# A change to a kernel

A Trainium2 kernel in raw Bass. Each change is traced through the code before it is run; then its result is given, and at the end why.

## The inputs

From the reference program:

~~~python
D_MODEL = 1024
BATCH = 1
SEQ = 512
DEPTH = 1
N_META = 16
BLOCK_Q = 128
A_HEADS = 8
A_HEAD_DIM = 64
A_WIDTH = A_HEADS * A_HEAD_DIM
IDX_HEADS = 8
IDX_DIM = 64
TOPK_MAX = 256
B_HEADS = 8
B_NOPE = 64
B_ROPE = 32
B_V = 64
B_WIDTH = B_HEADS * B_V
Q_LORA = 256
KV_LORA = 128
ROPE_THETA = 10000.0
REL_BUCKETS = 32
REL_MAX_DIST = 128
D_MIX = A_WIDTH + B_WIDTH
IN_SPLITS = (
    A_WIDTH,
    A_WIDTH,
    A_WIDTH,
    A_WIDTH,
    IDX_HEADS * IDX_DIM,
    IDX_DIM,
    IDX_HEADS,
    Q_LORA,
    KV_LORA,
    B_ROPE,
    B_WIDTH,
)
D_IN = sum(IN_SPLITS)
IN_OFFSETS = tuple(int(v) for v in np.cumsum(IN_SPLITS)[:-1])
ALPHA = (2.0 * DEPTH) ** 0.25
BETA = (8.0 * DEPTH) ** -0.25
LN_EPS = 1e-5
RMS_EPS = 1e-6
NEG = float(np.finfo(np.float32).min)
kernel_name = "hymba_dsa_mla_deepnorm"
_drawn_inputs = setup_inputs
def setup_inputs(seed: int = 0) -> dict:
    key = jax.random.key(seed)
    ks = jax.random.split(key, 16)
    f32 = jnp.float32
    nrm = lambda k, shape: jax.random.normal(k, shape, dtype=f32)
    return {
        "x": nrm(ks[0], (BATCH, SEQ, D_MODEL)),
        "meta_tokens": nrm(ks[1], (N_META, D_MODEL)),
        "ln_emb_g": 1.0 + 0.02 * nrm(ks[2], (D_MODEL,)),
        "ln_emb_b": 0.02 * nrm(ks[3], (D_MODEL,)),
        "w_in": nrm(ks[4], (DEPTH, D_MODEL, D_IN)) * D_MODEL ** -0.5,
        "w_uq": nrm(ks[5], (DEPTH, Q_LORA, B_HEADS * (B_NOPE + B_ROPE))) * Q_LORA ** -0.5,
        "q_norm_g": 1.0 + 0.02 * nrm(ks[6], (DEPTH, Q_LORA)),
        "w_ukv": nrm(ks[7], (DEPTH, KV_LORA, B_HEADS * (B_NOPE + B_V))) * KV_LORA ** -0.5,
        "kv_norm_g": 1.0 + 0.02 * nrm(ks[8], (DEPTH, KV_LORA)),
        "rel_bias": 0.2 * nrm(ks[9], (REL_BUCKETS, A_HEADS)),
        "w_out": nrm(ks[10], (DEPTH, D_MIX, D_MODEL)) * (D_MIX ** -0.5) * BETA,
        "ln_post_g": 1.0 + 0.02 * nrm(ks[11], (DEPTH, D_MODEL)),
        "ln_post_b": 0.02 * nrm(ks[12], (DEPTH, D_MODEL)),
    }
def setup_inputs(seed=0):
    import zlib
    import numpy as np
    out = dict(_drawn_inputs(seed))
    spreads = {}
    factors = {'ln_emb_g': 2.732,
     'ln_emb_b': 2.824,
     'q_norm_g': 8.0,
     'kv_norm_g': 8.0,
     'rel_bias': 8.0,
     'ln_post_g': 2.829,
     'ln_post_b': 2.887}
    for name, (base, spread) in spreads.items():
        noise = np.random.default_rng([zlib.crc32(name.encode()), seed]).standard_normal(out[name].shape)
        drawn = base * np.exp(spread * noise) if base else spread * noise
        out[name] = __import__('jax').numpy.asarray(drawn.astype(out[name].dtype))
    for name, factor in factors.items():
        out[name] = (out[name] * factor).astype(out[name].dtype)
    return out
~~~

## The kernel

This version passes the check below. Parts that the changes do not touch are left out, as marked.

~~~python
import math
from contextlib import ExitStack
import concourse.bass as bass
import concourse.mybir as mybir
import numpy as np
F32 = mybir.dt.float32
F32R = mybir.dt.float32r
BF16 = mybir.dt.bfloat16
ALU = mybir.AluOpType
ACT = mybir.ActivationFunctionType
AX_X = mybir.AxisListType.X
P = 128
D = 1024
DC = D // P
META = 16
NQ = 512
T = META + NQ
QT = NQ // P
TILES = [(4, META), (0, P), (1, P), (2, P), (3, P)]
CUT = (512, 512, 512, 320)
HIGH_BY_DVE = (2, 4, 6)
HEADS = 8
HD = 64
PAIRS = HEADS // 2
ROPE = 32
QL = 256
KVL = 128
TOPK = 128
PICKED = TOPK - META
ROUNDS = PICKED // 8
BUCKETS = 32
ALPHA = 2.0 ** 0.25
LN_EPS = 1e-5
RMS_EPS = 1e-6
SCALE_A = HD ** -0.5
SCALE_B = (HD + ROPE) ** -0.5
SCALE_W = HEADS ** -0.5
MASKED = -float(2.0 ** 100)
FUTURE = -1e38
TAKEN = -3.4e38
QA, KA, VA, GA, QI, KI, WI, CQ, CKV, KPE, GB = 0, 512, 1024, 1536, 2048, 2560, 2624, 2632, 2888, 3016, 3048
CHUNKS = [(128 * j, min(128, T - 128 * j)) for j in range(5)]
NK = [META + 128 * (i + 1) for i in range(QT)]
POFF = [0, 144, 416, 816]
PW = 1344
SOFF = [800, 0, 1024, 272]
UNITS = [[3, 1, 0], [2]]
CO = [0, 512, 912, 1184, 1328]
IOFF = [896, 1024, 512, 0]
IW = 1280
VECW = 656
RING = 4
RAW = 3
BLOCKS = ([("cq", 0), ("cq", 1), ("ckv", 0), ("kpe", 0), ("ki", 0)] + [("qi", p) for p in range(PAIRS)]
          + [("gate", c) for c in range(DC)] + [("uqpe", 0), ("uv", 0), ("uqk", 1)])
BLOCKS += [("va", 0), ("va", 1), ("va", 2), ("va", 3), ("uqk", 3)]
for _p in range(PAIRS):
    BLOCKS += [("qa", _p), ("ka", _p)]
BLOCKS += [("out", g) for g in range(8)]
WIDE = {("cq", 0), ("ckv", 0), ("va", 0), ("va", 2)}
EXTRA = [("out", 4), ("out", 5)]
NB = {b: n for n, b in enumerate(BLOCKS)}
UP = [(("uv", 0), 4), (("uqk", 1), 0), (("uqk", 1), 3), (("uqk", 3), 0)]
SLOT, PREV = [], []
_pos, _owner = 0, {}
for _b in BLOCKS:
    if _b in WIDE and _pos % 2:
        _pos += 1
    if _b in EXTRA:
        SLOT.append(RING + EXTRA.index(_b))
        PREV.append(None)
        continue
    SLOT.append(_pos % RING)
    PREV.append(_owner.get(_pos % RING))
    _owner[_pos % RING] = len(SLOT) - 1
    _pos += 1
LOW_BY_DVE = [n >= NB["qa", 1] and b not in (("out", 1), ("out", 3)) for n, b in enumerate(BLOCKS)]
def last_reader(b):
    kind, n = BLOCKS[b]
    return {"cq": ("cq", 0, 4), "ckv": ("ckv", 0, 4), "kpe": ("ckv", 0, 4), "ki": ("ki", 0, 1),
            "uqpe": ("qpe", 1, 1), "uv": ("kn", 0, 1), "uqk": ("kn", 2 if n == 1 else 3, 1), "va": ("va", n // 2, 4),
            "ka": ("ka", n, 1), "out": ("out", n, 3)}.get(kind, (kind, n, 0))
def schedule():
    order, loaded = [], [0]
    def need(block, extra=0):
        while loaded[0] < len(BLOCKS) and (loaded[0] <= NB[block] or extra):
            prev = PREV[loaded[0]]
            if (prev is not None and ("J",) + last_reader(prev) not in order
                    or BLOCKS[loaded[0]] in EXTRA and ("S", 2 * HEADS - 1) not in order):
                assert loaded[0] > NB[block], (block, BLOCKS[prev])
                break
            extra -= loaded[0] > NB[block]
            order.append(("W", loaded[0]))
            loaded[0] += 1
    def job(kind, n=0, m=0, extra=1):
        block = {"cq": ("cq", 1), "ckv": ("kpe", 0), "ki": ("ki", 0), "qpe": ("uqpe", 0), "uv": ("uv", 0),
                 "qn": UP[n % PAIRS][0], "kn": UP[n % PAIRS][0], "va": ("va", 2 * n + 1)}.get(kind, (kind, n))
        need(block)
        order.append(("J", kind, n, m))
        need(block, extra)
    for t in range(5):
        job("cq", 0, t)
    for t in range(5):
        job("ckv", 0, t)
    order.append(("RMS",))
    job("ki", 0, 0)
    job("ki", 0, 1)
    job("qi", 0)
    job("qi", 1)
    order.append(("LOW", 0))
    job("gate", 0)
    order.append(("LOW", 1))
    rounds = list(range(ROUNDS))
    for h in range(HEADS):
        order.append(("I", h))
        if h in (2, 4):
            job("gate", h // 2)
        if h in (1, 3):
            job("qi", h // 2 + 2)
        if h % 2:
            order.append(("RES", h // 2))
    for c in range(3, DC):
        job("gate", c)
        order.append(("TOPK", rounds.pop(0)))
        if c % 2:
            order.append(("TOPK", rounds.pop(0)))
    for g in range(2):
        job("qpe", g, 0)
        job("qpe", g, 1)
    order.append(("TOPK", rounds.pop(0)))
    for t in range(5):
        job("uv", 0, t)
    order.append(("ZERO",))
    job("qn", 0)
    job("kn", 0, 0)
    job("kn", 0, 1)
    va = [(g, t) for g in range(2) for t in range(5)]
    outs = [(g, t) for g in range(4) for t in range(QT)]
    for g in range(2 * HEADS):
        p = (g % HEADS) // 2
        more = p + 1 < PAIRS
        if g < HEADS:
            jobs = [("va", *va.pop(0)) for _ in range((2, 1, 1, 1, 2, 1, 2, 0)[g])]
            if g % 2 and more:
                jobs = [("qn", p + 1)] + jobs + [("kn", p + 1, 0), ("kn", p + 1, 1)]
            if g == HEADS - 1:
                jobs = [("qa", 0), ("ka", 0, 0), ("ka", 0, 1)]
        elif more:
            jobs = [("ka", p + 1, 0), ("ka", p + 1, 1)] if g % 2 else [("qa", p + 1)]
        else:
            jobs = [("out", *outs.pop(0)) for _ in range(6)]
        order += [("S", g), ("X", g)]
        values = [("PV", g - 2)] if g >= 2 else []
        if g < HEADS - 1:
            order += [("R", g)]
            if g == 0:
                order.append(("TOPK", rounds.pop(0)))
            if jobs[0][0] == "qn":
                job(*jobs.pop(0), extra=0)
            order += values
        elif not more:
            order += values
            job(*jobs.pop(0), extra=0)
            order += [("R", g)]
        else:
            order += [("R", g)]
        if g == HEADS - 1:
            order.append(("BIAS",))
        for j in jobs:
            job(*j, extra=int(j[0] == "out"))
        if HEADS - 1 <= g and more:
            order += values
        if g:
            order.append(("TP", g - 1))
        need(BLOCKS[0], 2)
        if g < HEADS and rounds:
            order.append(("TOPK", rounds.pop(0)))
        if g == HEADS - 3:
            assert not rounds
            order.append(("MASK",))
        if g == 2 * HEADS - 3:
            order += [("MIX", c) for c in (4, 5, 6, 7)]
        if g == 2 * HEADS - 2:
            order += [("MIX", 0), ("MIX", 1)]
    order += [("PV", 2 * HEADS - 2), ("TP", 2 * HEADS - 1), ("MIX", 2)]
    while outs:
        job("out", *outs.pop(0))
    order.append(("PV", 2 * HEADS - 1))
    need(("out", 5))
    order += [("EARLY", 0), ("EARLY", 1), ("MIX", 3)]
    for t in range(QT):
        job("out", 4, t)
        job("out", 5, t)
        order.append(("LNA", t))
        if t:
            order.append(("LNC", t - 1))
        job("out", 6, t)
        job("out", 7, t)
        order.append(("LNB", t))
    order.append(("LNC", QT - 1))
    return order
ORDER = schedule()
JOBS = [s[1:] for s in ORDER if s[0] == "J"]
NJ = {j: n for n, j in enumerate(JOBS)}
EMPTY = {"cq": (1, 0), "ckv": (1, 0), "ki": (2, 2), "qi": (2, 2), "gate": (1, 0), "qpe": (0, 1), "uv": (1, 0),
         "qn": (1, 1), "kn": (1, 1), "va": (1, 0), "qa": (2, 2), "ka": (4, 4), "out": (0, 1)}
BY_ACT, BY_DVE = [0], [0]
for _j in JOBS:
    BY_ACT.append(BY_ACT[-1] + EMPTY[_j[0]][0])
    BY_DVE.append(BY_DVE[-1] + EMPTY[_j[0]][1])
BLOCK_OF = {"cq": lambda n, m: [("cq", 0), ("cq", 1)], "ckv": lambda n, m: [("ckv", 0), ("kpe", 0)],
            "ki": lambda n, m: [("ki", 0)], "qpe": lambda n, m: [("uqpe", 0)], "uv": lambda n, m: [("uv", 0)],
            "qn": lambda n, m: [UP[n][0]], "kn": lambda n, m: [UP[n][0]],
            "va": lambda n, m: [("va", 2 * n), ("va", 2 * n + 1)]}
MIXED = [s[1] for s in ORDER if s[0] == "MIX"]
LAST_JOB = [NJ[last_reader(_b)] for _b in range(len(BLOCKS))]
LAST_IN_JOB = max(n for n, j in enumerate(JOBS) if j[0] != "out")
TOPK_OPS = 2 * QT
def build(nc, x, meta, ln_emb_g, ln_emb_b, rel_bias, ln_post_g, ln_post_b, weights, gains, onehot, cos_t,
          sin_t, out):
    bias_dram = nc.dram_tensor("bias_by_distance", (HEADS, P, VECW), F32, kind="Internal").ap()
    ctx = ExitStack()
    with ctx:
        def sb(name, shape, dt=F32, into=None):
            return (into or ctx).enter_context(nc.sbuf_tensor(name, shape, dt))
        def sem(name):
            return ctx.enter_context(nc.semaphore(name))
        res = sb("res", [P, QT, D])
        hh = sb("hh", [P, DC, T], F32R)
        hl = sb("hl", [P, DC, T], F32R)
        raw = sb("raw", [P, RAW, DC, P])
        wh = sb("wh", [P, DC, RING * P], F32R)
        wl = sb("wl", [P, DC, RING * P], F32R)
        pr = sb("pr", [P, 2, PW])
        pt = sb("pt", [P, 2, PW])
# ... lines 236 to 290 left out
        ps_s = ctx.enter_context(nc.psum_tensor("ps_s", [P, 1536], F32))
        ps_t = ctx.enter_context(nc.psum_tensor("ps_t", [P, 1024], F32))
        ps_o = ctx.enter_context(nc.psum_tensor("ps_o", [P, 512], F32))
        ps_j = ctx.enter_context(nc.psum_tensor("ps_j", [P, 2, 512], F32))
# ... lines 295 to 326 left out
        job_mm = sem("job_mm")
        job_act = sem("job_act")
        job_dve = sem("job_dve")
        rope_t = sem("rope_t")
# ... lines 331 to 358 left out
        def hbank(c):
            return (ps_s[:, 512:1024], ps_o[:, :], ps_t[:, 512:1024], ps_j[:, 1, :])[c % 4]
        def lbank(k):
            return (ps_s if k % 2 == 0 else ps_t)[:, 0:T]
        def cells(buf, b):
            kind = BLOCKS[b][0]
            rows = {"uv": 7, "uqk": 6 if BLOCKS[b][1] == 1 else 3}.get(kind, DC)
            cols = {"kpe": 72, "ki": HD}.get(kind, P)
            return buf[:, 0:rows, 0:cols]
        def raw_of(b):
            return cells(raw[:, b % RAW, :, :], b)
        def ring_of(high, b):
            buf, slot = (wh if high else wl), SLOT[b]
            if slot >= RING:
                buf, slot = (wxh if high else wxl), slot - RING
            return cells(buf[:, :, slot * P:slot * P + P], b)
        def low_made(eng, b):
            eng.wait_ge(w_low, LOW_BY_DVE[:b + 1].count(False))
            if any(LOW_BY_DVE[:b + 1]):
                eng.wait_ge(w_low_dve, LOW_BY_DVE[:b + 1].count(True))
        def slot_free(eng, b):
            if PREV[b] is not None:
                eng.wait_ge(job_mm, LAST_JOB[PREV[b]] + 1)
            if SLOT[b] >= RING:
                eng.wait_ge(s_neg, 4 * HEADS)
        def low_part(eng, b, done):
            eng.wait_ge(w_high, b + 1)
            slot_free(eng, b)
            eng.tensor_tensor(ring_of(False, b), raw_of(b), ring_of(True, b).bitcast(F32),
                              ALU.subtract).then_inc(done, 1)
        def high_part(act, b):
            act.wait_ge(raw_in[b % RAW], 16 * (b // RAW + 1))
            slot_free(act, b)
            act.activation(ring_of(True, b), raw_of(b), ACT.Copy).then_inc(w_high, 1)
        def q_free(act, kind, n):
            if kind == "qi" and n >= 2:
                act.wait_ge(i_mm, 3 * (2 * n - 2))
            if kind == "qa":
                act.wait_ge(i_mm, 3 * HEADS)
                if n >= 2:
                    act.wait_ge(s_mm, 2 * (HEADS + 2 * n - 2))
        def k_free(act, n):
            if n:
                act.wait_ge(s_mm, 2 * (HEADS + 2 * n))
            else:
                act.wait_ge(s_mm, 2 * HEADS)
                act.wait_ge(job_mm, NJ["kn", PAIRS - 1, 1] + 1)
                act.wait_ge(rope_t, 2)
                act.wait_ge(low_dve, 5)
                act.wait_ge(qpe_in, 32 * PAIRS)
        block = ctx.enter_context(nc.Block())
        @block.sync
        def _(sp):
# ... lines 412 to 416 left out
            sp.dma_start(oh_sb, onehot).then_inc(oh_in, 16)
            for b in range(len(BLOCKS)):
                if b >= RAW:
                    low_made(sp, b - RAW)
# ... lines 421 to 440 left out
        def _(pool):
# ... lines 442 to 455 left out
            for stage, *arg in ORDER:
                if stage == "W":
                    if not LOW_BY_DVE[arg[0]]:
                        low_part(pool, arg[0], w_low)
                elif stage == "RES":
# ... lines 461 to 470 left out
                elif stage == "R":
                    g = arg[0]
                    k = g % 2
                    for n, i in enumerate(UNITS[0] + UNITS[1]):
                        a = pr[:, k, POFF[i]:POFF[i] + NK[i]]
                        if n in (0, 3):
# ... lines 477 to 487 left out
        def _(act):
            def spread_bias(h):
                src = bass.AP(bias_dram.tensor, h * P * VECW, [[VECW - 1, P], [1, T]])
                act.dma_start(bias[:, h, :], src).then_inc(bias_in[h], 16)
# ... lines 492 to 504 left out
            for c in range(DC):
# ... lines 506 to 508 left out
                act.activation(tmp[:, c % 2, :], hbank(c), ACT.Identity, bias=bcol[:, c:c + 1],
                               scale=gcol[:, c:c + 1]).then_inc(h_aff, 1)
                if c not in HIGH_BY_DVE:
                    act.wait_ge(h_aff, c + 1)
                    act.activation(hh[:, c, META:T], tmp[:, c % 2, :], ACT.Copy).then_inc(h_high_act, 1)
# ... lines 514 to 520 left out
            for stage, *arg in ORDER:
# ... lines 522 to 524 left out
                elif stage == "J":
# ... lines 526 to 530 left out
                    if kind == "cq":
                        r = CHUNKS[m][1]
                        act.activation(low[0:r, m, 0:QL], bank[0:r, 0:QL], ACT.Copy).then_inc(job_act, 1)
                    elif kind == "ckv":
                        r = CHUNKS[m][1]
                        act.activation(low[0:r, m, QL:QL + 200], bank[0:r, 0:200], ACT.Copy).then_inc(job_act, 1)
                    elif kind == "ki":
                        for v in range(2):
                            act.activation(ki[HD * v:HD * v + HD, v, 264 * m:264 * m + 264], bank[0:HD, 0:264],
                                           ACT.Copy).then_inc(job_act, 1)
                    elif kind in ("qi", "qa"):
                        q_free(act, kind, n)
                        for e in range(2):
                            act.activation(qs[0:HD, n % 2, e, :], bank[HD * e:HD * e + HD, :], ACT.Copy,
                                           scale=SCALE_A).then_inc(job_act, 1)
                    elif kind == "gate":
                        if n == 0:
                            act.wait_ge(vec_out, 16)
                        act.activation(mix[:, n, :], bank, ACT.Silu).then_inc(job_act, 1)
                    elif kind == "uv":
                        r = CHUNKS[m][1]
                        act.activation(v_b[0:r, m, :], bank[0:r, :], ACT.Copy).then_inc(job_act, 1)
                    elif kind == "qn":
                        act.wait_ge(rope_t, n // 2 + 1)
                        if n:
                            act.wait_ge(s_mm, 4 * n)
                        for e in range(2):
                            r = 32 * ((2 * n + e) % 4)
                            act.dma_start(q_b[HD:HD + 32, e, :], qpe[r:r + 32, n // 2, :]).then_inc(qpe_in, 16)
                        act.activation(q_b[0:HD, 0, :], bank[0:HD, :], ACT.Copy).then_inc(job_act, 1)
                    elif kind == "kn":
                        if n:
                            act.wait_ge(s_mm, 4 * n)
                        act.activation(k_b[0:HD, 0, 264 * m:264 * m + 264], bank[0:HD, 0:264],
                                       ACT.Copy).then_inc(job_act, 1)
                    elif kind == "va":
                        r = CHUNKS[m][1]
                        if n == 0 and m == 0:
                            act.wait_ge(i_mm, 3 * HEADS)
                            act.wait_ge(i_add, 4)
                        act.activation(v_a[0:r, m, 256 * n:256 * n + 256], bank[0:r, 0:256],
                                       ACT.Copy).then_inc(job_act, 1)
                    elif kind == "ka":
                        k_free(act, n)
                        for e in range(2):
                            for v in range(2):
                                act.activation(ks[HD * v:HD * v + HD, e, v, 264 * m:264 * m + 264],
                                               bank[HD * e:HD * e + HD, 0:264], ACT.Copy).then_inc(job_act, 1)
                elif stage == "BIAS":
                    act.wait_ge(vec_out, 16)
# ... lines 581 to 586 left out
                elif stage == "RMS":
                    act.wait_ge(ssq, 10)
                    for k, n in enumerate((QL, KVL)):
                        act.activation(rq[:, k, :], sq[:, k, :], ACT.Sqrt, bias=eps_rms[:, 0:1],
                                       scale=1.0 / n).then_inc(root, 1)
# ... lines 592 to 605 left out
                elif stage == "I":
                    h = arg[0]
                    for u in range(3):
                        act.wait_ge(i_mm, 3 * h + u + 1)
                        if h >= 2:
                            act.wait_ge(i_add, 4 * (h - 1))
                        elif h == 0 and u == 0:
                            act.wait_ge(low_t, 4)
                        w = (512, 512, 256)[u]
                        act.activation(pr[:, h % 2, 512 * u:512 * u + w], ps_s[:, 512 * u:512 * u + w],
                                       ACT.Relu).then_inc(i_relu, 1)
                elif stage == "X":
                    g = arg[0]
                    k = g % 2
                    if HEADS <= g < 2 * HEADS - 1:
                        spread_bias(g - HEADS + 1)
                    for n, i in enumerate(UNITS[0] + UNITS[1]):
                        act.wait_ge(s_neg, 2 * g + (1 if n < 3 else 2))
                        if n == 0 and 2 <= g <= HEADS:
                            act.wait_ge(t_mm, 3 * (g - 1))
                        if n == 0 and g >= 2:
                            act.wait_ge(r_done, 2 * (g - 1))
                        if n == 0 and g < 2:
                            act.wait_ge(i_add, 4 * HEADS)
                        dst = pr[:, k, POFF[i]:POFF[i] + NK[i]]
# ... lines 631 to 660 left out
        def _(dve):
            dve.memset(eps_ln[:, :], LN_EPS).then_inc(eps, 1)
            dve.memset(eps_rms[:, :], RMS_EPS).then_inc(eps, 1)
            dve.wait_ge(eps, 2)
            for n in range(6):
                if n < 5:
                    t, r = TILES[n]
                    src = x_meta if t == 4 else res[:, t, :]
                    dve.wait_ge(x_in[t], 16)
                    dve.bn_stats(st[0:r, t, 0, :], src[0:r, 0:512]).then_inc(bn_s, 1)
                    dve.bn_stats(st[0:r, t, 1, :], src[0:r, 512:1024]).then_inc(bn_s, 1)
                if n:
                    u, q = TILES[n - 1]
                    dve.wait_ge(root, n)
                    dve.reciprocal(rstd[0:q, u:u + 1], rstd[0:q, u:u + 1]).then_inc(shift, 1)
                if n < 5:
                    dve.wait_ge(bn_s, 2 * n + 2)
                    dve.bn_aggr(mv[0:r, t, :], st[0:r, t, :, :].rearrange("p a b -> p (a b)")).then_inc(stats, 1)
                if n:
                    dve.wait_ge(shift, 2 * n - 1)
                    dve.scalar_tensor_tensor(out=nmr[0:q, u:u + 1], in0=mv[0:q, u, 0:1], scalar=-1.0,
                                             in1=rstd[0:q, u:u + 1], op0=ALU.mult, op1=ALU.mult).then_inc(shift, 1)
            mt = iw[:, 1024:1024 + P].rearrange("p (c n) -> p c n", c=DC)
            pm = ps_t[:, 0:P].rearrange("p (c n) -> p c n", c=DC)
            dve.wait_ge(par_in, 32)
            dve.wait_ge(x_t, 1)
            dve.tensor_tensor(mt, pm, gcol[:, :].unsqueeze(2).broadcast_to((P, DC, META)), ALU.mult).then_inc(meta_s, 1)
            dve.wait_ge(meta_s, 1)
            dve.tensor_tensor(mt, mt, bcol[:, :].unsqueeze(2).broadcast_to((P, DC, META)), ALU.add).then_inc(meta_s, 1)
            dve.wait_ge(meta_s, 2)
            dve.tensor_copy(hh[:, :, 0:META], mt).then_inc(meta_s, 1)
            dve.wait_ge(meta_s, 3)
            dve.tensor_tensor(hl[:, :, 0:META], mt, hh[:, :, 0:META].bitcast(F32), ALU.subtract).then_inc(meta_s, 1)
            for c in range(DC):
                if c in HIGH_BY_DVE:
                    dve.wait_ge(h_aff, c + 1)
                    dve.tensor_copy(hh[:, c, META:T], tmp[:, c % 2, :]).then_inc(h_high, 1)
                    dve.wait_ge(h_high, len([d for d in HIGH_BY_DVE if d <= c]))
                else:
                    dve.wait_ge(h_high_act, c + 1 - len([d for d in HIGH_BY_DVE if d <= c]))
                dve.tensor_tensor(hl[:, c, META:T], tmp[:, c % 2, :], hh[:, c, META:T].bitcast(F32),
                                  ALU.subtract).then_inc(h_low, 1)
            for stage, *arg in ORDER:
                if stage == "W":
                    if LOW_BY_DVE[arg[0]]:
                        low_part(dve, arg[0], w_low_dve)
                elif stage == "J":
                    kind, n, m = arg
                    j = NJ[kind, n, m]
                    bank = ps_j[:, j % 2, :]
                    if EMPTY[kind][1]:
                        dve.wait_ge(job_mm, j + 1)
                    if kind in ("cq", "ckv"):
                        r, k, w = CHUNKS[m][1], int(kind == "ckv"), (KVL if kind == "ckv" else QL)
                        a = low[0:r, m, QL * k:QL * k + w]
                        dve.wait_ge(job_act, BY_ACT[j + 1])
                        if kind == "cq" and m == 0:
                            dve.wait_ge(made, 6)
                        if k or m:
                            dve.wait_ge(ssq, 5 * k + m)
                        dve.tensor_tensor_reduce(tmp[0:r, 1, 0:w], a, a, 1.0, 0.0, ALU.mult, ALU.add,
                                                 sq[0:r, k, m:m + 1]).then_inc(ssq, 1)
                    elif kind == "ki":
                        dve.wait_ge(job_act, BY_ACT[j + 1])
                        s = slice(264 * m, 264 * m + 264)
                        for v in range(2):
                            dve.tensor_tensor(ki[HD - HD * v:P - HD * v, v, s], bank[0:HD, 0:264],
                                              ki[HD * v:HD * v + HD, v, s].bitcast(F32),
                                              ALU.subtract).then_inc(job_dve, 1)
                    elif kind in ("qi", "qa"):
                        dve.wait_ge(job_act, BY_ACT[j + 1])
                        for e in range(2):
                            dve.scalar_tensor_tensor(out=qs[HD:P, n % 2, e, :], in0=bank[HD * e:HD * e + HD, :],
                                                     scalar=SCALE_A, in1=qs[0:HD, n % 2, e, :].bitcast(F32),
                                                     op0=ALU.mult, op1=ALU.subtract).then_inc(job_dve, 1)
                    elif kind == "qpe":
                        tab = sin_sb if m else cos_sb
                        dve.wait_ge(tab_in, 32)
                        if n and not m:
                            dve.wait_ge(rope_t, n)
                        dve.tensor_tensor(tmp[:, m, :], bank, tab[:, META:T], ALU.mult).then_inc(job_dve, 1)
                        if m:
                            dve.wait_ge(job_dve, BY_DVE[j + 1])
                            dve.tensor_tensor(qpe[:, n, :], tmp[:, 0, :], tmp[:, 1, :], ALU.add).then_inc(rope_t, 1)
                    elif kind == "qn":
                        if n:
                            dve.wait_ge(s_mm, 4 * n)
                        dve.tensor_copy(q_b[0:HD, 1, :], bank[HD:P, :]).then_inc(job_dve, 1)
                    elif kind == "kn":
                        if n:
                            dve.wait_ge(s_mm, 4 * n)
                        dve.tensor_copy(k_b[0:HD, 1, 264 * m:264 * m + 264], bank[HD:P, 0:264]).then_inc(job_dve, 1)
                    elif kind == "ka":
                        dve.wait_ge(job_act, BY_ACT[j + 1])
                        s = slice(264 * m, 264 * m + 264)
                        for e in range(2):
                            for v in range(2):
                                dve.tensor_tensor(ks[HD - HD * v:P - HD * v, e, v, s],
                                                  bank[HD * e:HD * e + HD, 0:264],
                                                  ks[HD * v:HD * v + HD, e, v, s].bitcast(F32),
                                                  ALU.subtract).then_inc(job_dve, 1)
                    elif kind == "out":
                        y = res[:, m, 256 * (n % 4):256 * (n % 4) + 256]
                        if n == 0:
                            dve.wait_ge(res_done, 2 * m + 2)
                        if n < 4:
                            dve.scalar_tensor_tensor(out=y, in0=y, scalar=ALPHA, in1=bank[:, 0:256], op0=ALU.mult,
                                                     op1=ALU.add).then_inc(job_dve, 1)
                        else:
                            dve.wait_ge(job_dve, BY_DVE[NJ["out", n - 4, m] + 1])
                            dve.tensor_tensor(y, y, bank[:, 0:256], ALU.add).then_inc(job_dve, 1)
                elif stage == "RMS":
                    dve.wait_ge(root, 7)
                    dve.reciprocal(rq[:, :, :], rq[:, :, :]).then_inc(ssq, 1)
                    dve.wait_ge(ssq, 11)
                    for t, (_, r) in enumerate(CHUNKS):
                        for k, (a, b) in enumerate([(0, QL), (QL, QL + KVL)]):
                            dve.tensor_scalar(low[0:r, t, a:b], low[0:r, t, a:b], rq[0:r, k, t:t + 1], None,
                                              ALU.mult).then_inc(ssq, 1)
                elif stage == "LOW":
                    for c in range(2) if arg[0] == 0 else ():
                        dve.wait_ge(low_act, c + 1)
                        dve.scalar_tensor_tensor(out=cql[:, c, :], in0=lbank(c)[:, META:T], scalar=qg[:, c:c + 1],
                                                 in1=cqh[:, c, :].bitcast(F32), op0=ALU.mult,
                                                 op1=ALU.subtract).then_inc(low_dve, 1)
                    if arg[0] == 0:
                        continue
                    dve.wait_ge(low_act, 3)
                    dve.scalar_tensor_tensor(out=ckl[:, :], in0=lbank(2), scalar=kvg[:, 0:1],
                                             in1=ckh[:, :].bitcast(F32), op0=ALU.mult,
                                             op1=ALU.subtract).then_inc(low_dve, 1)
                    dve.wait_ge(low_act, 4)
                    dve.wait_ge(tab_in, 32)
                    dve.tensor_tensor(k_b[64:96, 0, :], lbank(3)[0:32, :], cos_sb[0:32, :], ALU.mult).then_inc(kp, 1)
                    dve.tensor_tensor(k_b[64:96, 1, :], lbank(3)[32:64, :], sin_sb[32:64, :],
                                      ALU.mult).then_inc(low_dve, 1)
                    dve.wait_ge(kp, 1)
                    dve.wait_ge(low_dve, 4)
                    dve.tensor_tensor(k_b[64:96, 0, :], k_b[64:96, 0, :], k_b[64:96, 1, :], ALU.add).then_inc(kp, 1)
                    dve.wait_ge(kp, 2)
                    dve.tensor_copy(k_b[64:96, 1, :], k_b[64:96, 0, :]).then_inc(low_dve, 1)
                elif stage == "I":
                    h = arg[0]
                    if h == 0:
                        dve.wait_ge(wi_cp, 1)
                        dve.wait_ge(made, 10)
                        dve.wait_ge(vec_mm, 2)
                    for n, (i, u) in enumerate([(3, 0), (2, 1), (0, 1), (1, 2)]):
                        s = slice(IOFF[i], IOFF[i] + P * (i + 1))
                        dve.wait_ge(i_relu, 3 * h + u + 1)
                        if h:
                            dve.wait_ge(i_add, 4 * (h - 1) + n + 1)
                        dve.scalar_tensor_tensor(out=iw[:, s], in0=pr[:, h % 2, s], scalar=wi[:, i, h:h + 1],
                                                 in1=iw[:, s] if h else ci[:, NQ - P * (i + 1):NQ],
                                                 op0=ALU.mult, op1=ALU.add).then_inc(i_add, 1)
                elif stage == "TOPK":
                    r = arg[0]
                    if r == 0:
# ... lines 819 to 836 left out
                elif stage == "S":
# ... lines 838 to 845 left out
                    n = 0
                    for u, tiles in enumerate(UNITS):
                        dve.wait_ge(s_mm, 2 * g + u + 1)
                        n0 = n
# ... lines 850 to 862 left out
                elif stage == "R":
                    g = arg[0]
                    k = g % 2
                    if g >= 2:
                        dve.wait_ge(scaled, 4 * (g - 1))
                    for u, (a, b) in enumerate([(0, 3), (3, 4)]):
                        dve.wait_ge(e_done, 4 * g + b)
                        dve.reciprocal(rden[:, k, a:b], den[:, k, a:b]).then_inc(r_done, 1)
                elif stage == "TP":
# ... lines 872 to 882 left out
                    last.then_inc(t_dve, 1)
                elif stage == "PV" and arg[0] % 2:
                    g = arg[0]
                    c = (g // 2 + 4) % 8
                    dve.wait_ge(o_mm, g + 1)
                    dve.wait_ge(job_act, BY_ACT[NJ["gate", c, 0] + 1])
                    dve.tensor_tensor(mix[:, c, :], ps_o[:, :], mix[:, c, :], ALU.mult).then_inc(o_mix, 1)
                elif stage == "MIX":
# ... lines 891 to 918 left out
        def _(pe):
# ... lines 920 to 926 left out
            pe.wait_ge(par_in, 32)
            for n, (a, b) in enumerate([(0, 512), (512, VECW)]):
                pe.matmul(ps_s[0:HEADS, 1024 * n:1024 * n + b - a], rb[:, :], oh_sb[:, a:b], start=True,
                          stop=True).then_inc(vec_mm, 1)
# ... lines 931 to 939 left out
            def passes(dst, weights, states, rows, flip=False, ready=None, part=(True, True)):
                (wa, wb), (ha, hb) = weights, states
                n, count = 0, 3 * len(rows)
                for r in rows:
                    if ready:
                        ready(r)
                    for w, h in ((wa, ha), (wa, hb), (wb, ha)):
                        a, b = (h(r), w(r)) if flip else (w(r), h(r))
                        last = pe.matmul(dst, a, b, start=n == 0 and part[0], stop=n == count - 1 and part[1])
                        n += 1
                return last
            def both(high, low_, f):
                return (lambda r: f(high, r)), (lambda r: f(low_, r))
            def output_part(n, m, start, end):
                high, low_, s = wh, wl, SLOT[NB["out", n]] * P
                if s >= RING * P:
                    high, low_, s = wxh, wxl, s - RING * P
                base = 4 if n < 4 else 0
                def ready(i):
                    pe.wait_ge(mix_h, MIXED.index(base + i) + 1)
                    pe.wait_ge(mix_l, MIXED.index(base + i) + 1)
                dst = ps_j[:, NJ["out", n, m] % 2, 0:256].rearrange("p (a n) -> p a n", a=2)
                return passes(dst, both(high, low_, lambda x, i: x[:, 2 * i:2 * i + 2, s:s + P]),
                              both(hh, hl, lambda x, i: x[:, base + i, m * P:m * P + P]), range(start, end),
                              flip=True, ready=ready if n in (0, 4, 5) and m == 0 else None, part=(start == 0, end == 4))
            for stage, *arg in ORDER:
                if stage == "EARLY":
                    n = 4 + arg[0]
                    j = NJ["out", n, 0]
                    pe.wait_ge(w_high, NB["out", n] + 1)
                    low_made(pe, NB["out", n])
                    pe.wait_ge(job_act, BY_ACT[j - 1])
                    pe.wait_ge(job_dve, BY_DVE[j - 1])
                    output_part(n, 0, 0, 3)
                elif stage == "J":
                    kind, n, m = arg
                    j = NJ[kind, n, m]
                    bank = ps_j[:, j % 2, :]
                    b = max(NB[x] for x in BLOCK_OF.get(kind, lambda n, m, k=kind: [(k, n)])(n, m))
                    first = min(NB[x] for x in BLOCK_OF.get(kind, lambda n, m, k=kind: [(k, n)])(n, m))
                    pe.wait_ge(w_high, b + 1)
                    low_made(pe, b)
                    if j >= 2:
                        pe.wait_ge(job_act, BY_ACT[j - 1])
                        if BY_DVE[j - 1]:
                            pe.wait_ge(job_dve, BY_DVE[j - 1])
                    s = SLOT[first] * P
                    if kind in ("cq", "ckv", "va", "out"):
                        w = {"cq": QL, "ckv": 200, "va": 256, "out": 256}[kind]
                        if kind == "out":
                            early = n in (4, 5) and m == 0
                            last = output_part(n, m, 3 if early else 0, 4)
                        else:
                            t0, r = CHUNKS[m]
                            last = passes(bank[0:r, 0:w], both(wh, wl, lambda x, c: x[:, c, s:s + w]),
                                          both(hh, hl, lambda x, c: x[:, c, t0:t0 + r]), range(DC), flip=True,
                                          ready=(lambda c: pe.wait_ge(h_low, c + 1)) if j == 0 else None)
                    elif kind in ("qi", "qa", "gate"):
                        last = passes(bank, both(wh, wl, lambda x, c: x[:, c, s:s + P]),
                                      both(hh, hl, lambda x, c: x[:, c, META:T]), range(DC))
# ... lines 1000 to 1003 left out
                    elif kind in ("qpe", "qn"):
                        if kind == "qpe" and n == 0 and m == 0:
                            pe.wait_ge(low_act, 2)
                            pe.wait_ge(low_dve, 2)
# ... lines 1008 to 1022 left out
                elif stage == "LOW":
                    pe.wait_ge(ssq, 21)
                    pe.wait_ge(vec_cp, 2)
                    for k in (2 * arg[0], 2 * arg[0] + 1):
                        a, b = [(0, P), (P, QL), (QL, QL + KVL), (QL + KVL, 456)][k]
                        if k >= 2:
                            pe.wait_ge(low_act, k - 1)
                            pe.wait_ge(low_dve, k - 1)
                        for t, (t0, r) in enumerate(CHUNKS):
                            last = pe.transpose(lbank(k)[0:b - a, t0:t0 + r], low[0:r, t, a:b], ident[0:r, 0:r])
                        last.then_inc(low_t, 1)
# ... lines 1034 to 1040 left out
                elif stage == "I":
                    h = arg[0]
                    if h == 0:
                        n = NJ["ki", 0, 1] + 1
                        pe.wait_ge(job_act, BY_ACT[n])
                        pe.wait_ge(job_dve, BY_DVE[n])
                        pe.wait_ge(low_act, 3)
                        pe.wait_ge(low_dve, 3)
                    if h % 2 == 0:
                        n = NJ["qi", h // 2, 0] + 1
                        pe.wait_ge(job_act, BY_ACT[n])
                        pe.wait_ge(job_dve, BY_DVE[n])
                    for u, tiles in enumerate([[3], [2, 0], [1]]):
                        if h:
                            pe.wait_ge(i_relu, 3 * (h - 1) + u + 1)
# ... lines 1056 to 1062 left out
                elif stage == "S":
                    g = arg[0]
                    e = g % 2
                    p = (g % HEADS) // 2
                    if g < HEADS and e == 0:
                        n = NJ["kn", p, 1] + 1
                        pe.wait_ge(job_act, BY_ACT[n])
                        pe.wait_ge(job_dve, BY_DVE[n])
                        pe.wait_ge(qpe_in, 32 * (p + 1))
                        if p == 0:
                            pe.wait_ge(low_dve, 5)
                    if g >= HEADS and e == 0:
                        n = max(NJ["ka", p, 1], NJ["qa", p, 0]) + 1
                        pe.wait_ge(job_act, BY_ACT[n])
                        pe.wait_ge(job_dve, BY_DVE[n])
                        if p == 0:
                            pe.wait_ge(masked, QT + 1)
                    for u, tiles in enumerate(UNITS):
                        if g == 0:
                            pe.wait_ge(i_relu, 3 * HEADS)
# ... lines 1083 to 1104 left out
                elif stage == "TP":
# ... lines 1106 to 1126 left out
                    pe.wait_ge(t_act, 2 * g + 1)
                    for n, (i, j) in enumerate([(2, 2), (3, 2), (3, 3)]):
                        a = POFF[i] + P * j
                        last = pe.transpose(ps_t[:, n * P:(n + 1) * P], src[:, a:a + P], ident[:, :])
                    last.then_inc(t_mm, 1)
                elif stage == "PV":
# ... lines 1133 to 1135 left out
                    if g == 0:
                        pe.wait_ge(wi_cp, 1)
                        pe.wait_ge(job_act, BY_ACT[NJ["uv", 0, 4] + 1])
                    if g == HEADS:
                        pe.wait_ge(job_act, BY_ACT[NJ["va", 1, 4] + 1])
                    if e == 0 and g:
                        pe.wait_ge(o_mix, g // 2)
                    pe.wait_ge(t_act, 2 * g + 2)
                    pe.wait_ge(t_dve, g + 1)
                    for j, (t0, r) in enumerate(CHUNKS):
                        q0 = max(0, P * j - META)
                        last = pe.matmul(ps_o[HD * e:HD * e + HD, q0:NQ], v[0:r, j, HD * h:HD * h + HD],
                                         pt[0:r, k, CO[j]:CO[j] + NQ - q0], start=j == 0, stop=j == 4)
                    last.then_inc(o_mm, 1)
def weight_blocks(w_in, w_uq, w_ukv, w_out):
    got = np.zeros((len(BLOCKS), P, DC, P), np.float32)
    win = w_in[0].reshape(DC, P, -1).transpose(1, 0, 2)
    wout = w_out[0].reshape(DC, P, -1).transpose(1, 0, 2)
    wuq = w_uq[0].reshape(2, P, HEADS, HD + ROPE).transpose(1, 0, 2, 3)
    wukv = w_ukv[0].reshape(P, HEADS, 2 * HD)
    swap = [*range(ROPE // 2, ROPE), *range(ROPE // 2)]
    for b, (kind, n) in enumerate(BLOCKS):
        if kind == "kpe":
            got[b, :, :, 0:32] = win[:, :, KPE:KPE + 32]
# ... lines 1160 to 1166 left out
        elif kind in ("uv", "uqk"):
            if kind == "uv":
                got[b, :, 0:4] = wukv[:, :, HD:].reshape(P, 4, P)
            for p, (block, row) in enumerate(UP):
                if block == (kind, n):
                    got[b, :, row:row + 2] = wuq[:, :, 2 * p:2 * p + 2, 0:HD].reshape(P, 2, P)
# ... lines 1173 to 1178 left out
        else:
            first = {"cq": CQ + n * P, "ckv": CKV, "qi": QI + n * P, "va": VA + n * P, "qa": QA + n * P,
                     "ka": KA + n * P, "gate": (GA if n < 4 else GB) + (n % 4) * P}[kind]
            got[b] = win[:, :, first:first + P]
    return got
def tables():
    half = BUCKETS // 2
    k = np.arange(VECW)
    dist = np.maximum(np.where(k <= T, NK[-1] - P - k, NK[-1] - P + VECW - k), 0)
    far = half + (np.log(np.maximum(dist, 1).astype(np.float32) / np.float32(half))
                  / np.float32(math.log(128 / half)) * np.float32(BUCKETS - half)).astype(np.int32)
    bucket = np.where(dist < half, dist, np.minimum(far, BUCKETS - 1))
    onehot = (np.arange(BUCKETS)[:, None] == bucket[None, :]).astype(np.float32)
    freq = np.float32(10000.0) ** (-np.arange(0, ROPE, 2, dtype=np.float32) / np.float32(ROPE))
    ang = np.arange(T, dtype=np.float32)[None, :] * freq.astype(np.float32)[:, None]
    cos, sin = np.cos(ang), np.sin(ang)
    return onehot, np.tile(np.concatenate([cos, cos]), (4, 1)), np.tile(np.concatenate([-sin, sin]), (4, 1))
NAMES = ["x", "meta_tokens", "ln_emb_g", "ln_emb_b", "rel_bias", "ln_post_g", "ln_post_b"]
def kernel(**inputs):
# ... lines 1198 to 1207 left out
    args = [nc.dram_tensor(n, a.shape, mybir.dt.from_np(a.dtype), kind="ExternalInput").ap()
            for n, a in arrays.items()]
    out = nc.dram_tensor("out", (1, NQ, D), F32, kind="ExternalOutput").ap()
# ... lines 1211 to 1214 left out
~~~

## The check

Each version is built for the chip and then run in the instruction-level simulator with its race detector on. The run must end, and the outputs must be finite and agree with the reference within bounds. A version can fail by a data race, a semaphore race, a deadlock, NaN or inf, wrong values, a read of memory that it has not written, or a refusal by the build. The simulator fills memory that was never written with NaN and refuses most reads of bytes that still belong to an earlier tile.

## Change 1, to the kernel above

~~~diff
--- before.py
+++ after.py
@@ -74,7 +74,7 @@
     PREV.append(_owner.get(_pos % RING))
     _owner[_pos % RING] = len(SLOT) - 1
     _pos += 1
-LOW_BY_DVE = [n >= NB["qa", 1] and b not in (("out", 1), ("out", 3)) for n, b in enumerate(BLOCKS)]
+LOW_BY_DVE = [b in (("out", 0), ("out", 2), ("out", 4)) for b in BLOCKS]
 def last_reader(b):
     kind, n = BLOCKS[b]
     return {"cq": ("cq", 0, 4), "ckv": ("ckv", 0, 4), "kpe": ("ckv", 0, 4), "ki": ("ki", 0, 1),
@@ -166,13 +166,16 @@
             order += [("R", g)]
         if g == HEADS - 1:
             order.append(("BIAS",))
+        if g >= HEADS - 1:
+            need(BLOCKS[0], 2)
         for j in jobs:
             job(*j, extra=int(j[0] == "out"))
         if HEADS - 1 <= g and more:
             order += values
         if g:
             order.append(("TP", g - 1))
-        need(BLOCKS[0], 2)
+        if g < HEADS - 1:
+            need(BLOCKS[0], 2)
         if g < HEADS and rounds:
             order.append(("TOPK", rounds.pop(0)))
         if g == HEADS - 3:
@@ -721,15 +724,15 @@
                         dve.tensor_tensor_reduce(tmp[0:r, 1, 0:w], a, a, 1.0, 0.0, ALU.mult, ALU.add,
                                                  sq[0:r, k, m:m + 1]).then_inc(ssq, 1)
                     elif kind == "ki":
-                        dve.wait_ge(job_act, BY_ACT[j + 1])
                         s = slice(264 * m, 264 * m + 264)
                         for v in range(2):
+                            dve.wait_ge(job_act, BY_ACT[j] + v + 1)
                             dve.tensor_tensor(ki[HD - HD * v:P - HD * v, v, s], bank[0:HD, 0:264],
                                               ki[HD * v:HD * v + HD, v, s].bitcast(F32),
                                               ALU.subtract).then_inc(job_dve, 1)
                     elif kind in ("qi", "qa"):
-                        dve.wait_ge(job_act, BY_ACT[j + 1])
                         for e in range(2):
+                            dve.wait_ge(job_act, BY_ACT[j] + e + 1)
                             dve.scalar_tensor_tensor(out=qs[HD:P, n % 2, e, :], in0=bank[HD * e:HD * e + HD, :],
                                                      scalar=SCALE_A, in1=qs[0:HD, n % 2, e, :].bitcast(F32),
                                                      op0=ALU.mult, op1=ALU.subtract).then_inc(job_dve, 1)
@@ -751,10 +754,10 @@
                             dve.wait_ge(s_mm, 4 * n)
                         dve.tensor_copy(k_b[0:HD, 1, 264 * m:264 * m + 264], bank[HD:P, 0:264]).then_inc(job_dve, 1)
                     elif kind == "ka":
-                        dve.wait_ge(job_act, BY_ACT[j + 1])
                         s = slice(264 * m, 264 * m + 264)
                         for e in range(2):
                             for v in range(2):
+                                dve.wait_ge(job_act, BY_ACT[j] + 2 * e + v + 1)
                                 dve.tensor_tensor(ks[HD - HD * v:P - HD * v, e, v, s],
                                                   bank[HD * e:HD * e + HD, 0:264],
                                                   ks[HD * v:HD * v + HD, e, v, s].bitcast(F32),
~~~

### Trace

**Step 1. The hunks.**
- Hunk 1: `LOW_BY_DVE` is now true only for ("out",0), ("out",2), ("out",4). It touches which engine runs `low_part`, the counts on `w_low` and `w_low_dve`, and the writes to `wl`/`wxl`.
- Hunk 2: `need(BLOCKS[0], 2)` moves before the jobs of the trip for g ≥ 7. It touches the place of the "W" stages in `ORDER`.
- Hunk 3: in "ki", VectorE waits on `job_act` ≥ `BY_ACT[j] + v + 1` per copy. It touches `ki` and `ps_j[:, j % 2, :]`.
- Hunk 4: the same for "qi"/"qa" with `BY_ACT[j] + e + 1`. It touches `qs` and `ps_j`.
- Hunk 5: the same for "ka" with `BY_ACT[j] + 2*e + v + 1`. It touches `ks` and `ps_j`.

**Step 2. Hunk 1, counts.** Block numbers: cq 0–1, ckv 2, kpe 3, ki 4, qi 5–8, gate 9–16, uqpe 17, uv 18, uqk1 19, va 20–23, uqk3 24, qa0 25, ka0 26, qa1 27, ka1 28, qa2 29, ka2 30, qa3 31, ka3 32, out 33–40. VectorE now makes blocks 33, 35 and 37; GpSimd makes the rest.
Do the waits follow the new split? `low_made` waits `w_low` ≥ `LOW_BY_DVE[:b + 1].count(False)` and `w_low_dve` ≥ `.count(True)`.
- b=27: 28 on `w_low`, and no wait on `w_low_dve`.
- b=33: 33 and 1.
- b=40: 38 and 3.

Each semaphore is incremented by one engine, in block order, and the counts come from the same list. They match.
Are the operands legal? `low_part` reads `raw` and `wh`/`wxh` and writes `wl`/`wxl`. `raw`, `wh` and `wl` are SBUF by `sb(...)`. The allocation of `wxh`/`wxl` is left out. No PSUM operand is visible for GpSimd.

**Step 3. Hunk 2, order.** `need(BLOCKS[0], 2)` appends up to two "W" stages, and breaks when `last_reader(prev)` is not yet in `order`. The assert `loaded[0] > NB[block]` has `NB[block]` = 0 in this call, so it holds. Each `job` still calls `need(block)` first, so its own block is loaded if the early call broke off.
Can a "W" wait on a job that comes later in the stream? `slot_free` waits `job_mm` ≥ `LAST_JOB[PREV[b]] + 1`, and `need` emits W only after that job is in `order`. For the EXTRA blocks, ("S",15) must be in `order`; at g=15 `order += [("S", g), ("X", g)]` comes before the new call. The waits of `slot_free` therefore point backwards in `ORDER`. The sync queue's wait `low_made(sp, b - RAW)` points at an earlier W as well. The lines that increment `s_neg` are left out. No cycle appears in the printed lines.

**Step 4. Hunk 3, the numbers.** The jobs run: cq j=0..4, ckv j=5..9, ("ki",0,0) j=10, ("ki",0,1) j=11. `EMPTY` gives one ScalarE increment for each cq and ckv job, so `BY_ACT[10]` = 10 and `BY_ACT[11]` = 12. The bank for j=10 is `ps_j[:, 0, :]`: 512 fp32 values, one bank.
ScalarE issues:
- v=0: `act.activation(ki[0:64, 0, 0:264], bank[0:HD, 0:264], ACT.Copy)`, taking `job_act` to 11.
- v=1: `ki[64:128, 1, 0:264]` from the same `bank[0:HD, 0:264]`, taking `job_act` to 12.

VectorE before the change waited for 12 once. It now waits for 11 before v=0 and for 12 before v=1.

**Step 5. Hunk 3, SBUF.** Is the SBUF input ready? VectorE v=0 reads `ki[0:64, 0, s]`, written by ScalarE v=0 (count 11), and writes `ki[64:128, 0, s]`. ScalarE v=1 writes `ki[64:128, 1, s]`, which has a different second index and so different bytes. VectorE v=1 reads `ki[64:128, 1, s]` after count 12. The SBUF side is closed by these two waits.

**Step 6. Hunk 3, PSUM.** VectorE v=0 is released at `job_act` = 11 and reads `bank[0:HD, 0:264]`. ScalarE v=1, the next instruction on ScalarE's queue, reads `bank[0:HD, 0:264]` too: the same bank, partitions 0–63, quadrants 0 and 1, the same columns.
Does any line order the two?
- The ScalarE loop `for v in range(2)` has no wait between its copies. Lines 526–530 at the head of the stage are left out, and they run before both copies.
- VectorE's other wait is `dve.wait_ge(job_mm, j + 1)` = 11, which orders it after TensorE's matmuls, not after ScalarE's v=1 copy.
- VectorE v=0 does not wait for count 12.

The Trainium skill, "PSUM — Partial Sum Buffer", states that two different engines on one bank × quadrant at once raise `PSUM_COLLISION`, a ScalarE read against a VectorE read included, and that colliding readers mostly get wrong data. The removed wait for 12 was the line that kept ScalarE off the bank while VectorE read it. ScalarE v=1 and VectorE v=0 become ready on the same event and nothing orders them: this is a bank conflict. For j=11 it repeats on `ps_j[:, 1, :]`, with `BY_ACT[11]` = 12, a wait for 13, and ScalarE's copy to 14 still running.

**Step 7. Hunk 4.** ("qi",0) is j=12, bank `ps_j[:, 0, :]`, `BY_ACT[12]` = 14. VectorE e=0 waits for 15 and reads `bank[0:64, :]` while ScalarE e=1 reads `bank[64:128, :]`. These are quadrants 0–1 against 2–3, which the same skill page measured as clean on the chip. In SBUF, VectorE e=0 writes `qs[64:128, 0, 0, :]` and ScalarE e=1 writes `qs[0:64, 0, 1, :]`, which are disjoint. Where `q_free` waits, its waits precede ScalarE's first copy, so the count of that copy carries them to VectorE's write. By quadrant this hunk holds; whether the detector judges by whole bank, the Trainium skill does not say.

**Step 8. Hunk 5.** For a "ka" job with base B = `BY_ACT[j]`, ScalarE copies (e,v) = (0,0), (0,1), (1,0), (1,1) give B+1 to B+4.
- VectorE (0,0) is released at B+1 and reads `bank[0:64, 0:264]` while ScalarE (0,1) reads the same partitions.
- VectorE (1,0) is released at B+3 and reads `bank[64:128, 0:264]` while ScalarE (1,1) reads the same partitions.

The `ks` bytes are covered pair by pair, as in step 5, and `k_free` precedes the first copy. The same conflict appears twice in each of the eight ka jobs, from g=7 to the last pair.

**Step 9. Bank reuse.** TensorE's job j+2 waits `job_act` ≥ `BY_ACT[j+1]` and `job_dve` ≥ `BY_DVE[j+1]`. `EMPTY` and the increment totals are unchanged (2/2, 2/2, 4/4), so both readers finish before the bank is rewritten.

**Step 10. Weighing.** The semaphore counts, the SBUF dependencies and the schedule order hold in the printed lines. The first fault is at j=10: VectorE's v=0 read of `ps_j[0:64, 0, 0:264]`, released at `job_act` = 11, is unordered with ScalarE's v=1 read of the same bank and quadrants. The missing order exists on every schedule and comes well before the ka jobs or any effect of hunks 1 and 2. The remaining doubt is whether the detector reports a read against a read on a PSUM bank. The forecast is a PSUM bank conflict reported as a race.

Verdict before the run: it fails with a data race (chance of passing: 15 in 100).

### Result

The version failed with a data race.

~~~text
PsumBankConflict: PSUM bank conflict (core 0): DVE READ(ps_j) and the earlier Activation READ(ps_j) both use PSUM bank 6, partitions 0-31, and nothing orders them: the earlier instruction is Activation instruction #46 and engine DVE is only synchronized with Activation instructions through #45.
Prior Instruction I-545 : ACT Activation out=[dt.float32r@ki_set+68112:[[1056, 64], [1, 264]]] in=[dt.float32@ps_j_set:[[1024, 64], [1, 264]], 0, 1, 0] func=ActivationFunctionType.Copy  update:S[job_act]++1
Current Instruction I-1339 : DVE TensorTensor wait:S[job_act]>=11 out=[dt.float32r@ki_set+67584:[[1056, 64], [1, 264]]] in=[dt.float32@ps_j_set:[[1024, 64], [1, 264]], dt.float32@ki_set:[[1056, 64], [1, 264]]] op=AluOpType.subtract  update:S[job_dve]++1
~~~

## Trying a fix

Step 6 found it: VectorE's `job_act` >= 11 leaves its read of bank 6, partitions 0-31, unordered with Activation #46. A repair must wait for both same-half ScalarE copies: `BY_ACT[j + 1]` in "ki", and `BY_ACT[j] + 2 * e + 2` in "ka", step 8's same slip.

~~~diff
--- before.py
+++ after.py
@@ -726,6 +726,6 @@
                     elif kind == "ki":
                         s = slice(264 * m, 264 * m + 264)
+                        dve.wait_ge(job_act, BY_ACT[j + 1])
                         for v in range(2):
-                            dve.wait_ge(job_act, BY_ACT[j] + v + 1)
                             dve.tensor_tensor(ki[HD - HD * v:P - HD * v, v, s], bank[0:HD, 0:264],
                                               ki[HD * v:HD * v + HD, v, s].bitcast(F32),
@@ -757,6 +757,6 @@
                         s = slice(264 * m, 264 * m + 264)
                         for e in range(2):
+                            dve.wait_ge(job_act, BY_ACT[j] + 2 * e + 2)
                             for v in range(2):
-                                dve.wait_ge(job_act, BY_ACT[j] + 2 * e + v + 1)
                                 dve.tensor_tensor(ks[HD - HD * v:P - HD * v, e, v, s],
                                                   bank[HD * e:HD * e + HD, 0:264],
~~~

In "ki" VectorE starts after count 12. In "ka" each half is read after both of its ScalarE copies, while any running copy reads the other two quadrants. No increment total changes. The split in "qi", "qa" and "ka" rests on a check by quadrant, which "partitions 0-31" in the message suggests. The moved "W" stages and the new `LOW_BY_DVE` have not yet been run to the end, so a hidden second fault remains possible. Chance of passing: 85 in 100.

The patched version passed the check.

The run confirms that the patched version meets the simulator's check; it was not run on a chip. The patch cures the fault, giving up the whole early release in "ki" and part of it in "ka". The "ka" hunk was not tested alone. "A repair must wait for both same-half ScalarE copies" is too strong: ScalarE's second same-half copy could wait for VectorE's first read instead.

## Why change 1 failed

The deciding rule comes from the Trainium skill, "PSUM — Partial Sum Buffer": two engines may not use one bank × quadrant at once, read against read included. Before the change, `dve.wait_ge(job_act, BY_ACT[j + 1])` held VectorE back until all of the job's ScalarE reads were done, in "ki" and in "ka". A chip would be harmed when the reads overlap: the run ends with status 1004 and the colliding readers mostly get wrong data.

The trace in hindsight. The forecast was right, by the right cause; step 6 decided it. The message settles step 10's doubt: the detector reports read against read. The patched version leaves the "qi"/"qa" waits as changed, so step 7's doubt closes for the simulator: different quadrants of one bank are accepted. Step 8's "ka" conflict was not run alone; the patched version does not have it. Steps 2, 3 and 6 rested partly on left-out lines (the `wxh`/`wxl` allocation, the `s_neg` increments, the head of ScalarE's "J" stage) and said so.

To carry over. When a wait for all of one engine's PSUM accesses is split into per-instruction waits, check more than the SBUF data: list the PSUM banks and partitions that the first engine's remaining instructions still read or write, and confirm that each one that shares a bank × quadrant with the released instruction is ordered against it.
